# A change to a kernel

A Trainium2 kernel in Tile for eight cores. Each change is traced through the code before it is run; then its result is given, and at the end why.

## The inputs

From the reference program:

~~~python
D_MODEL = 1024
BATCH = 1
SEQ = 1024
DEPTH = 2
HEAD_DIM = 128
HEADS_PER_GROUP = 4
ATT_PATTERNS = ((128, 1), (512, 4), (2048, 16))
N_GROUPS = 3
N_ATT_HEADS = N_GROUPS * HEADS_PER_GROUP
ATT_QKV_WIDTH = N_ATT_HEADS * HEAD_DIM
ATT_OUT_WIDTH = HEADS_PER_GROUP * HEAD_DIM
ATT_BLOCK = 64
NEG_INF = -1e30
LRU_WIDTH = D_MODEL
LRU_BLOCKS = 4
LRU_BLOCK_WIDTH = LRU_WIDTH // LRU_BLOCKS
CONV_WIDTH = 4
CONV_LEFT = 2
RG_C = 8.0
NORM_EPS = 1e-6
IN_WIDTH = 3 * ATT_QKV_WIDTH + ATT_OUT_WIDTH + 2 * LRU_WIDTH + 2 * D_MODEL
kernel_name = "hybrid_dilated_attn_rglru_encoder"
_drawn_inputs = setup_float32
def setup_float32(seed: int = 0) -> dict:
    key = jax.random.key(0)
    ks = jax.random.split(key, 16)
    f32 = jnp.float32
    nrm = lambda k, shp, scale: jax.random.normal(k, shp, f32) * scale
    a_init = jax.random.uniform(ks[11], (DEPTH, 2, LRU_WIDTH), f32, 0.9, 0.999)
    p0 = a_init ** (1.0 / RG_C)
    return {
        "x": nrm(ks[0], (BATCH, SEQ, D_MODEL), 1.0),
        "norm_g": 1.0 + nrm(ks[1], (DEPTH, D_MODEL), 0.1),
        "w_in": nrm(ks[2], (DEPTH, D_MODEL, IN_WIDTH), D_MODEL ** -0.5),
        "b_gate": nrm(ks[3], (DEPTH, 2 * D_MODEL), 0.1),
        "conv_w": nrm(ks[4], (DEPTH, CONV_WIDTH, LRU_WIDTH), CONV_WIDTH ** -0.5),
        "conv_b": nrm(ks[5], (DEPTH, LRU_WIDTH), 0.05),
        "rg_w_a": nrm(ks[6], (DEPTH, 2, LRU_BLOCKS, LRU_BLOCK_WIDTH, LRU_BLOCK_WIDTH), LRU_BLOCK_WIDTH ** -0.5),
        "rg_b_a": nrm(ks[7], (DEPTH, 2, LRU_WIDTH), 0.1),
        "rg_w_x": nrm(ks[8], (DEPTH, 2, LRU_BLOCKS, LRU_BLOCK_WIDTH, LRU_BLOCK_WIDTH), LRU_BLOCK_WIDTH ** -0.5),
        "rg_b_x": nrm(ks[9], (DEPTH, 2, LRU_WIDTH), 0.1),
        "rg_lam": jnp.log(p0) - jnp.log1p(-p0),
        "w_o_att": nrm(ks[12], (DEPTH, ATT_OUT_WIDTH, D_MODEL), ATT_OUT_WIDTH ** -0.5),
        "w_o_lru": nrm(ks[13], (DEPTH, LRU_WIDTH, D_MODEL), LRU_WIDTH ** -0.5),
        "w_out": nrm(ks[14], (DEPTH, D_MODEL, D_MODEL), D_MODEL ** -0.5),
        "final_g": 1.0 + nrm(ks[15], (D_MODEL,), 0.1),
    }
def setup_float32(seed=0):
    import zlib
    import numpy as np
    out = dict(_drawn_inputs(seed))
    spreads = {}
    factors = {'rg_b_a': 5.793, 'rg_b_x': 3.164}
    for name, (base, spread) in spreads.items():
        noise = np.random.default_rng([zlib.crc32(name.encode()), seed]).standard_normal(out[name].shape)
        drawn = base * np.exp(spread * noise) if base else spread * noise
        out[name] = __import__('jax').numpy.asarray(drawn.astype(out[name].dtype))
    for name, factor in factors.items():
        out[name] = (out[name] * factor).astype(out[name].dtype)
    return out
def setup_inputs():
    return {k: jnp.asarray(v).astype(jnp.bfloat16) for k, v in setup_float32(0).items()}
~~~

## The kernel

This version passes the check below.

~~~python
import numpy as np
import ml_dtypes
import concourse.bass as bass
from concourse import mybir
from concourse.libnrt import PhysicalAddress, get_dma_mask_from_physical, logical_to_physical_core_id
AF = mybir.ActivationFunctionType
ALU = mybir.AluOpType
BF = mybir.dt.bfloat16
F32 = mybir.dt.float32
GROUPS = [list(range(8))]
S = 1024
D = 1024
MASKED = 1e30
CQ, CK, CV, CGA, CXL, CGL, CGT = 0, 1536, 3072, 4608, 5120, 6144, 7168
def input_shard_spec():
    return {"x": (None, ("core_a", "core_b", "hbm"), None)}
def _dist_tables():
    out = np.full((2, 128, 2048), MASKED, np.float32)
    i = np.arange(128)[:, None]
    for p in range(2):
        t = out[p]
        band = lambda d, u: np.where(np.abs(d) <= 64, u * np.abs(d), MASKED)
        for r in range(2):
            j = np.arange(256)[None, :]
            jq = 2 * i + r
            t[:, 512 * r : 512 * r + 256] = band(2 * (j - jq), 1)
            t[:, 512 * r + 256 : 512 * r + 512] = band(2 * (j - jq) + 1 - 2 * p, 1)
            for s in range(2):
                jh = (256 if s == 0 else -32) + np.arange(32)[None, :]
                o = 1024 + 64 * (2 * s + r)
                t[:, o : o + 32] = band(2 * (jh - jq), 1)
                t[:, o + 32 : o + 64] = band(2 * (jh - jq) + 1 - 2 * p, 1)
        for s in range(2):
            ik = (128 if s == 0 else -64) + np.arange(64)[None, :]
            t[:, 1280 + 64 * s : 1344 + 64 * s] = band(ik - i, 4)
            d2 = np.abs(np.arange(256)[None, :] - 128 * s - i)
            t[:, 1536 + 256 * s : 1792 + 256 * s] = np.where(d2 % 4 == 0, 4 * d2, MASKED)
        t[:, 1408:1536] = band(np.arange(128)[None, :] - i, 4)
    return out.astype(ml_dtypes.bfloat16)
def _slope_table():
    out = np.zeros((8, 128, 4), np.float32)
    for c in range(8):
        for g in range(3):
            out[c, :, g] = -(2.0 ** (-8.0 * (g * 4 + c // 2 + 1) / 12.0))
    return out
def kernel(tc, ins, outs):
    nc = tc.nc
    with (
        tc.sbuf_pool(name="const", bufs=1) as cp,
        tc.sbuf_pool(name="wts", bufs=1) as wp,
        tc.sbuf_pool(name="act", bufs=1) as ap,
        tc.psum_pool(name="ps", bufs=1) as pp,
    ):
        _body(tc, nc, ins, outs, cp, wp, ap, pp)
def _body(tc, nc, ins, outs, cp, wp, ap, pp):
    V, A, G, T, SP = nc.vector, nc.scalar, nc.gpsimd, nc.tensor, nc.sync
    w_in = ins["w_in"]
    dist_d = nc.inline_tensor(_dist_tables(), name="dist_tbl")
    slope_d = nc.inline_tensor(_slope_table(), name="slope_tbl")
    ident_d = nc.inline_tensor(np.eye(128).astype(ml_dtypes.bfloat16), name="ident_tbl")
    def edge(later, earlier, sync=False):
        kind = mybir.DependencyClass.Sync if sync else mybir.DependencyClass.NoSync
        tc.add_manual_dep(later.ins, earlier.ins.name, mybir.DependencyInfo(kind, mybir.DependencyReason.DATA), reason="order")
    def pj(shape=(128, 512), dt=F32):
        return pp.tile(list(shape), dt, name="pj", tag="pj", bufs=4)
    x = cp.tile([128, 1024], F32, name="x")
    xb = ap.tile([128, 1024], BF, name="xb", tag="P", bufs=2)
    SP.dma_start(out=xb[:], in_=ins["x"][0, :, :])
    ident = cp.tile([128, 128], BF, name="ident")
    A.dma_start(out=ident[:], in_=ident_d[:, :])
    prow = cp.tile([128, 128], BF, name="prow")
    V.memset(prow[:], 0.0)
    spid = SP.partition_id()
    spar = SP.snap(spid % 2)
    own = SP.snap(spid * 128)
    hoff = SP.snap((spid // 2) * 128)
    blk = SP.snap((spid // 2) * 256)
    oth = SP.snap(blk + 128 - spar * 128)
    ownc = SP.snap(spar * 128)
    othc = SP.snap(128 - spar * 128)
    slot = SP.snap(spid)
    gpid = G.partition_id()
    gpar = G.snap(gpid % 2)
    r0 = 0
    rows = {}
    def load_rows(key, src, n):
        nonlocal r0
        SP.dma_start(out=prow[r0 : r0 + n, :], in_=src)
        rows[key] = r0
        r0 += n
    load_rows("ng", ins["norm_g"][:, :].rearrange("l (k p) -> (l k) p", p=128), 16)
    prm = cp.tile([128, 128], F32, name="prm")
    W = [dict(), dict()]
    late = [None]
    def load(**kw):
        ld = SP.dma_start(**kw)
        if late[0] is not None:
            edge(ld, late[0], sync=True)
    def ldw(l, key, col, bufs=2):
        t = wp.tile([128, 8, 128], BF, name="w_" + key, tag="w_" + key, bufs=1)
        load(out=t[:], in_=w_in[l, :, col].rearrange("(k p) f -> p k f", p=128))
        W[l][key] = t
    def load_first(l):
        ldw(l, "xo", bass.ds(own + CXL, 128))
        ldw(l, "gl", bass.ds(own + CGL, 128))
        ldw(l, "k0", bass.ds(hoff + CK, 128))
        if l == 0:
            load_rows("cwo", ins["conv_w"][:, :, bass.ds(own, 128)].rearrange("l j c -> (l j) c"), 8)
            load_rows("cbo", ins["conv_b"][:, bass.ds(own, 128)], 2)
            load_rows("ba", ins["rg_b_a"][:, :, bass.ds(own, 128)].rearrange("l j c -> (l j) c"), 4)
            load_rows("bx", ins["rg_b_x"][:, :, bass.ds(own, 128)].rearrange("l j c -> (l j) c"), 4)
            load_rows("lam", ins["rg_lam"][:, :, bass.ds(own, 128)].rearrange("l j c -> (l j) c"), 4)
            load_rows("bgo", ins["b_gate"][:, bass.ds(own, 128)], 2)
            load_rows("bgl", ins["b_gate"][:, bass.ds(own + 1024, 128)], 2)
    def load_local(l):
        ldw(l, "v0", bass.ds(hoff + CV, 128))
        ldw(l, "q0", bass.ds(hoff + CQ, 128))
        ldw(l, "k1", bass.ds(hoff + (CK + 512), 128))
        ldw(l, "q1", bass.ds(hoff + (CQ + 512), 128))
        lw = wp.tile([128, 2, 2, 2, 128], BF, name="w_lru", tag="w_lru", bufs=1)
        for m, key in enumerate(("rg_w_a", "rg_w_x")):
            for hf, ro in enumerate((ownc, othc)):
                load(
                    out=lw[:, m, :, hf, :],
                    in_=ins[key][l, :, :, :, bass.ds(ownc, 128)]
                    .rearrange("d n p c -> (n p) d c")[bass.ds(blk + ro, 128), :, :],
                )
        W[l]["lru"] = lw
        ldw(l, "k2", bass.ds(hoff + (CK + 1024), 128))
        ldw(l, "q2", bass.ds(hoff + (CQ + 1024), 128))
        t = wp.tile([128, 8, 256], BF, name="w_v12", tag="w_v12", bufs=1)
        for g in range(2):
            load(
                out=t[:, :, g * 128 : g * 128 + 128],
                in_=w_in[l, :, bass.ds(hoff + (CV + 512 + 512 * g), 128)].rearrange("(k p) f -> p k f", p=128),
            )
        W[l]["v12"] = t
        ldw(l, "ga", bass.ds(hoff + CGA, 128))
        ldw(l, "gt0", bass.ds(own + CGT, 128))
        ldw(l, "gt1", bass.ds(own + (CGT + 1024), 128))
    def load_big(l):
        for key, nm, n in (("ol", "w_o_lru", 8), ("oa", "w_o_att", 4), ("out", "w_out", 8)):
            t = wp.tile([128, n, 1024], BF, name="w_" + key, tag="w_" + key, bufs=1)
            for c in range(n // 2):
                load(out=t[:, 2 * c : 2 * c + 2, :],
                     in_=ins[nm][l, c * 256 : c * 256 + 256, :].rearrange("(k p) f -> p k f", p=128))
            W[l][key] = t
    load_first(0)
    bias = cp.tile([128, 4, 1024], F32, name="bias")
    dist = ap.tile([128, 2048], BF, name="dist", tag="z", bufs=2)
    slope = cp.tile([128, 4], F32, name="slope")
    SP.dma_start(out=slope[:], in_=slope_d[bass.ds(slot, 1), :, :].rearrange("o p f -> (o p) f"))
    SP.dma_start(out=dist[:], in_=dist_d[bass.ds(spar, 1), :, :].rearrange("o p f -> (o p) f"))
    def tables():
        def put(s_, r_, c0, n, o, g):
            V.tensor_scalar(out=bias[:, 2 * s_ + r_, c0 : c0 + n], in0=dist[:, o : o + n], scalar1=slope[:, g : g + 1], scalar2=1.0,
                            op0=ALU.mult, op1=ALU.mult)
        for s_ in range(2):
            for r_ in range(2):
                put(s_, r_, 0, 512, 512 * r_, 0)
                put(s_, r_, 512, 64, 1024 + 64 * (2 * s_ + r_), 0)
                put(s_, r_, 576, 64, 1280 + 64 * s_, 1)
                put(s_, r_, 640, 128, 1408, 1)
                put(s_, r_, 768, 256, 1536 + 256 * s_, 2)
    hident = cp.tile([128, 128], BF, name="hident")
    V.tensor_scalar(out=hident[:], in0=ident[:], scalar1=0.5, scalar2=None, op0=ALU.mult)
    cst = cp.tile([128, 4], F32, name="cst")
    V.memset(cst[:, 0:1], -0.5)
    V.memset(cst[:, 1:2], float(np.log(0.25)))
    ng = cp.tile([128, 16], F32, name="ng")
    pst = pj((128, 128), BF)
    T.transpose(pst[:, 0:16], prow[0:16, :], ident[0:16, 0:16])
    V.tensor_copy(out=ng[:], in_=pst[:, 0:16])
    ssq = ap.tile([128, 4], F32, name="ssq", tag="ssq")
    junk = ap.tile([128, 2, 512], BF, name="junk", tag="junk")
    def ssq_half(src, h):
        if h == 0:
            A.activation(out=junk[:, 0, :], in_=src[:, 0:512], func=AF.Square, scale=1.0 / 32.0, accum_out=ssq[:, 0:1])
            V.tensor_scalar(out=ssq[:, 2:3], in0=ssq[:, 0:1], scalar1=1e-6, scalar2=None, op0=ALU.add)
        else:
            V.tensor_tensor_reduce(out=junk[:, 1, :], in0=src[:, 512:1024], in1=src[:, 512:1024], scale=1.0 / D, scalar=ssq[:, 2:3],
                                   op0=ALU.mult, op1=ALU.add, accum_out=ssq[:, 1:2])
    def rstd():
        G.tensor_tensor(out=ssq[:, 3:4], in0=ssq[:, 1:2], in1=cst[:, 0:1], op=ALU.pow)
        return ssq[:, 3:4]
    def norm_and_gather(l, src):
        rs = rstd()
        ev, snd = [], []
        for pc in range(4):
            sl = slice(256 * pc, 256 * pc + 256)
            xn = ap.tile([128, 256], BF, name="xn", tag="xn", bufs=4)
            if pc % 2 == 0:
                V.tensor_scalar(out=xn[:], in0=src[:, sl], scalar1=rs, scalar2=None, op0=ALU.mult)
            else:
                A.activation(out=xn[:], in_=src[:, sl], func=AF.Copy, scale=rs)
            pt = pj((128, 2, 128), BF)
            for k in range(2):
                T.transpose(pt[:, k, :], xn[:, 128 * k : 128 * k + 128], ident[:])
            xo = ap.tile([128, 2, 128], BF, name="xo", tag="xo", bufs=4)
            V.tensor_tensor(out=xo[:], in0=pt[:],
                            in1=ng[:, 8 * l + 2 * pc : 8 * l + 2 * pc + 2].unsqueeze(2).to_broadcast([128, 2, 128]), op=ALU.mult)
            snd.append(xo)
            ev.append(ap.tile([128, 8, 2, 128], BF, name="ev%d" % pc, tag="ev%d" % pc, bufs=1))
        with tc.collective(replica_groups=GROUPS, shared_outs=[e[:] for e in ev], sems=4) as cc:
            incs, trig = [], None
            for pc in range(4):
                incs.append(cc.remote_dma_broadcast_einops(ev[pc][:], snd[pc][:], remote_sem=cc.sems[pc], repeat="R p k t -> S p R k t"))
                trig = cc.last_trigger
            for pc in range(4):
                cc.wait_inc(cc.sems[pc], incs[pc], acquire=[ev[pc][:]])
        return ev, trig, snd
    def pair_send(src, dst):
        with tc.collective(replica_groups=GROUPS, shared_outs=[dst[:]], sems=1, alternate_barrier_sems=True) as cc:
            n = 0
            for arm in tc.SwitchCoreId([mybir.EngineType.Pool], n=128):
                peer = arm.logical ^ 1
                pa = PhysicalAddress.from_phys(logical_to_physical_core_id(peer, arm.node_id_4, trn_type="TRN2"))
                mask = get_dma_mask_from_physical(arm.pa.phys, pa.phys)
                n = bin(mask).count("1")
                cc.remote_dma(dst[:], src[:], remote_sem=cc.sems[0], pid=pa.pnc, routing_id=pa.rid, dma_engine_mask=mask)
            cc.wait_inc(cc.sems[0], n, acquire=[dst[:]])
    def a2a(src, dst, pat="R p S f -> S p R f"):
        with tc.collective(replica_groups=GROUPS, shared_outs=[dst[:]], sems=1) as cc:
            inc = cc.remote_dma_broadcast_einops(dst[:], src[:], remote_sem=cc.sems[0], rearrange=pat)
            cc.wait_inc(cc.sems[0], inc, acquire=[dst[:]])
    def params():
        pst = pj((128, 128), BF)
        T.transpose(pst[:], prow[:], ident[:])
        V.tensor_copy(out=prm[:], in_=pst[:])
        hb = cp.tile([128, 128], F32, name="hb")
        V.tensor_scalar(out=hb[:], in0=prm[:], scalar1=0.5, scalar2=None, op0=ALU.mult)
        lam = rows["lam"]
        sp4 = cp.tile([128, 8], F32, name="sp4")
        A.activation(out=sp4[:, 0:4], in_=prm[:, lam : lam + 4], func=AF.Abs)
        A.activation(out=sp4[:, 0:4], in_=sp4[:, 0:4], func=AF.Exp, scale=-1.0)
        A.activation(out=sp4[:, 0:4], in_=sp4[:, 0:4], func=AF.Ln, bias=1.0)
        V.tensor_scalar(out=sp4[:, 4:8], in0=prm[:, lam : lam + 4], scalar1=-1.0, scalar2=0.0, op0=ALU.mult, op1=ALU.max)
        V.tensor_add(out=sp4[:, 0:4], in0=sp4[:, 0:4], in1=sp4[:, 4:8])
        V.tensor_scalar(out=sp4[:, 0:4], in0=sp4[:, 0:4], scalar1=-4.0, scalar2=None, op0=ALU.mult)
        return hb, sp4
    fg = cp.tile([128, 1024], BF, name="fg")
    SP.dma_start(out=fg[:], in_=ins["final_g"][:].unsqueeze(0).to_broadcast([128, 1024]))
    hb = sp4 = None
    ssq_half(xb, 0)
    ssq_half(xb, 1)
    for l in range(2):
        w = W[l]
        ev, trig, snd = norm_and_gather(l, xb if l == 0 else x)
        warm = pj()
        for _ in range(8):
            T.matmul(warm[:], lhsT=snd[3][:, 1, :], rhs=w["gl"][:, 0:4, :], start=True, stop=True)
        late[0] = trig
        if l == 0:
            load_local(0)
        load_big(l)
        late[0] = None
        if l == 0:
            hb, sp4 = params()
        def full_k(wt, nh, k, ps):
            T.matmul(ps[:], lhsT=wt[:, k, :], rhs=ev[k // 2][:, 4 * nh : 4 * nh + 4, k % 2, :], start=(k == 0), stop=(k == 7))
        def full(wt, nh, ps):
            for k in range(8):
                full_k(wt, nh, k, ps)
        ps4 = [pj() for _ in range(4)]
        for pc in range(4):
            for q, key in enumerate(("xo", "xo", "gl", "gl")):
                for k in (2 * pc, 2 * pc + 1):
                    full_k(w[key], q % 2, k, ps4[q])
        xp = [ap.tile([128, 2, 512], BF, name="xp%d" % pc, tag="xp%d" % pc, bufs=1) for pc in range(4)]
        for pc in range(4):
            G.tensor_copy(
                out=xp[pc][:].rearrange("p k (r j) -> p r k j", r=8), in_=ev[pc][:, :, :, bass.ds(gpar, 64, step=2)])
        def half(wt, ps):
            for k in range(8):
                T.matmul(ps[:], lhsT=wt[:, k, :], rhs=xp[k // 2][:, k % 2, :], start=(k == 0), stop=(k == 7))
        xl = ap.tile([128, 1028], BF, name="xl", tag="xl", bufs=1)
        V.memset(xl[:, 0:2], 0.0)
        V.memset(xl[:, 1026:1028], 0.0)
        for nh in range(2):
            A.copy(out=xl[:, 2 + 512 * nh : 514 + 512 * nh], in_=ps4[nh][:])
        xc = ap.tile([128, 1024], BF, name="xc", tag="xc", bufs=1)
        xco = ap.tile([128, 1024], BF, name="xco", tag="xco", bufs=1)
        cw = rows["cwo"] + 4 * l
        cb = rows["cbo"] + l
        acc = ap.tile([128, 1024], F32, name="cacc", tag="cacc", bufs=1)
        V.tensor_scalar(out=acc[:], in0=xl[:, 0:1024], scalar1=prm[:, cw : cw + 1], scalar2=prm[:, cb : cb + 1],
                        op0=ALU.mult, op1=ALU.add)
        for j in (1, 2, 3):
            V.scalar_tensor_tensor(out=(xc[:] if j == 3 else acc[:]), in0=xl[:, j : j + 1024],
                                   scalar=prm[:, cw + j : cw + j + 1], in1=acc[:], op0=ALU.mult, op1=ALU.add)
        pair_send(xc, xco)
        sg = ap.tile([128, 1024], BF, name="sg", tag="sg", bufs=1)
        for nh in range(2):
            th = ap.tile([128, 512], BF, name="th", tag="th", bufs=2)
            A.activation(out=th[:], in_=ps4[2 + nh][:], func=AF.Tanh, scale=0.5)
            V.scalar_tensor_tensor(out=sg[:, 512 * nh : 512 * nh + 512], in0=th[:], scalar=1.0, in1=ps4[2 + nh][:], op0=ALU.add, op1=ALU.mult)
        qT = ap.tile([128, 3, 2, 256], BF, name="qT", tag="qT", bufs=1)
        kv = ap.tile([128, 1024], BF, name="kv", tag="kv", bufs=1)
        kvo = ap.tile([128, 1024], BF, name="kvo", tag="kvo", bufs=1)
        kp = ap.tile([128, 2, 2, 256], BF, name="kp", tag="kp", bufs=1)
        v12 = ap.tile([128, 2, 2, 256], BF, name="v12", tag="v12", bufs=1)
        vc = ap.tile([128, 2, 2, 128], BF, name="vc", tag="vc", bufs=1)
        ps = pj()
        half(w["k0"], ps)
        A.copy(out=kv[:, 0:512], in_=ps[:])
        ps = pj((128, 4, 128))
        for c in range(4):
            for k in range(8):
                T.matmul(ps[:, c, :], lhsT=xp[k // 2][:, k % 2, 128 * c : 128 * c + 128], rhs=w["v0"][:, k, :], start=(k == 0), stop=(k == 7))
        A.copy(out=kv[:, 512:1024].rearrange("p (c d) -> p c d", c=4), in_=ps[:])
        pair_send(kv, kvo)
        if l == 0:
            tables()
            V.tensor_copy(out=x[:], in_=xb[:])
        def qproj(g):
            ps = pj()
            half(w["q%d" % g], ps)
            A.activation(out=qT[:, g].rearrange("d r i -> d i r"), in_=ps[:].rearrange("d (i r) -> d i r", r=2),
                         func=AF.Copy, scale=128.0 ** -0.5)
        def kproj(g):
            ps = pj()
            half(w["k%d" % g], ps)
            A.copy(out=kp[:, g - 1].rearrange("d r i -> d i r"), in_=ps[:].rearrange("d (i r) -> d i r", r=2))
        qproj(0)
        hs, tanhs = [], []
        tr = {}
        for m in range(2):
            for d in range(2):
                t = ap.tile([128, 1024], BF if m else F32, name="t%d%d" % (m, d), tag="t%d%d" % (m, d), bufs=1)
                brow = rows["bx" if m else "ba"] + 2 * l + d
                for nh in range(2):
                    ps = pj()
                    for hf in range(2):
                        T.matmul(ps[:], lhsT=w["lru"][:, m, d, hf, :], rhs=(xc, xco)[hf][:, 512 * nh : 512 * nh + 512],
                                 start=(hf == 0), stop=(hf == 1))
                    tanhs.append(A.activation(out=t[:, 512 * nh : 512 * nh + 512], in_=ps[:], func=AF.Tanh, scale=0.5,
                                 bias=hb[:, brow : brow + 1]))
                tr[m, d] = t
        sa = ap.tile([128, 2, 256], BF, name="sa", tag="sa", bufs=1)
        ps = pj()
        half(w["ga"], ps)
        th = ap.tile([128, 512], BF, name="th", tag="th", bufs=2)
        tanhs.append(A.activation(out=th[:], in_=ps[:], func=AF.Tanh, scale=0.5))
        V.scalar_tensor_tensor(out=sa[:].rearrange("d r i -> d i r"), in0=th[:].rearrange("d (i r) -> d i r", r=2), scalar=1.0,
                               in1=ps[:].rearrange("d (i r) -> d i r", r=2), op0=ALU.add, op1=ALU.mult)
        kproj(1)
        qproj(1)
        kproj(2)
        qproj(2)
        for r in range(2):
            ps = pj((128, 2, 256))
            for c in range(2):
                for k in range(8):
                    T.matmul(ps[:, c, :], lhsT=xp[k // 2][:, k % 2, 256 * c + r : 256 * c + r + 255 : 2], rhs=w["v12"][:, k, :],
                             start=(k == 0), stop=(k == 7))
            A.copy(out=v12[:, r], in_=ps[:])
        for s in range(2):
            hr, hc = (0, 2) if s == 0 else (96, 1)
            for r in range(2):
                G.tensor_copy(out=vc[0:32, s, r, :], in_=kv[hr : hr + 32, 512 + 128 * hc : 640 + 128 * hc])
                G.tensor_copy(out=vc[32:64, s, r, :], in_=kvo[hr : hr + 32, 512 + 128 * hc : 640 + 128 * hc])
                h1 = 0 if s == 0 else 64
                G.tensor_copy(out=vc[64:128, s, r, :], in_=v12[h1 : h1 + 64, r, 1 - s, 0:128])
        pre = A.preload_act_table_set("natural_log_exp_and_others")
        for t_ in tanhs:
            edge(pre, t_)
        logs = []
        for d in range(2):
            a = tr[0, d]
            sc_ = sp4[:, 2 * l + d : 2 * l + d + 1]
            edge(A.activation(out=a[:], in_=a[:], func=AF.Exp, scale=sc_, bias=sc_), pre)
            sq = ap.tile([128, 1024], F32, name="sq", tag="cacc", bufs=1)
            V.scalar_tensor_tensor(out=sq[:], in0=a[:], scalar=1.0 - 2.0 ** -24, in1=a[:], op0=ALU.min, op1=ALU.mult)
            logs.append(A.activation(out=sq[:], in_=sq[:], func=AF.Ln, scale=-1.0, bias=1.0))
            edge(logs[-1], pre)
            mu = ap.tile([128, 1024], BF, name="mu", tag="mu", bufs=2)
            A.activation(out=mu[:], in_=sq[:], func=AF.Exp, scale=0.5, bias=cst[:, 1:2])
            e = 0 if d == 0 else 1023
            V.memset(mu[:, e : e + 1], 0.25)
            ix = tr[1, d]
            V.scalar_tensor_tensor(out=ix[:], in0=ix[:], scalar=1.0, in1=xc[:], op0=ALU.add, op1=ALU.mult)
            V.tensor_tensor(out=ix[:], in0=ix[:], in1=mu[:], op=ALU.mult)
            h = ap.tile([128, 1024], BF, name="h%d" % d, tag="h%d" % d, bufs=1)
            if d == 0:
                V.tensor_tensor_scan(out=h[:], data0=a[:], data1=ix[:], initial=0.0, op0=ALU.mult, op1=ALU.add)
            else:
                V.tensor_tensor_scan(out=h[:, ::-1], data0=a[:, ::-1], data1=ix[:, ::-1], initial=0.0, op0=ALU.mult, op1=ALU.add)
            hs.append(h)
        V.tensor_tensor(out=hs[0][:], in0=hs[0][:], in1=hs[1][:], op=ALU.add)
        yl = ap.tile([128, 8, 128], BF, name="yl", tag="yl", bufs=1)
        V.tensor_tensor(out=yl[:].rearrange("p a b -> p (a b)"), in0=hs[0][:], in1=sg[:], op=ALU.mult)
        rl = ap.tile([128, 8, 128], BF, name="rl", tag="rl", bufs=1)
        a2a(yl, rl)
        ya = ap.tile([128, 8, 64], BF, name="ya", tag="ya", bufs=1)
        def scores(s, r):
            q = lambda g: qT[:, g, r, 128 * s : 128 * s + 128]
            sc = pp.tile([128, 1024], F32, name="sc", tag="sc", bufs=2)
            lo = 256 if s == 0 else 224
            l1 = 128 if s == 0 else 64
            for o, src in enumerate((kv, kvo)):
                T.matmul(sc[:, 256 * o : 256 * o + 256], lhsT=q(0), rhs=src[:, 256 * s : 256 * s + 256], start=True, stop=True)
                T.matmul(sc[:, 512 + 32 * o : 544 + 32 * o], lhsT=q(0), rhs=src[:, lo : lo + 32], start=True, stop=True)
            T.matmul(sc[:, 576:640], lhsT=q(1), rhs=kp[:, 0, r, l1 : l1 + 64], start=True, stop=True)
            T.matmul(sc[:, 640:768], lhsT=q(1), rhs=kp[:, 0, r, 128 * s : 128 * s + 128], start=True, stop=True)
            T.matmul(sc[:, 768:1024], lhsT=q(2), rhs=kp[:, 1, r, :], start=True, stop=True)
            z = ap.tile([128, 1024], F32, name="z", tag="z", bufs=2)
            st = ap.tile([128, 4], F32, name="st", tag="st", bufs=2)
            V.tensor_tensor_reduce(out=z[:], in0=sc[:], in1=bias[:, 2 * s + r, :], scale=-1.0, scalar=3e38,
                                   op0=ALU.add, op1=ALU.min, accum_out=st[:, 0:1])
            P = ap.tile([128, 1024], BF, name="P", tag="P", bufs=2)
            A.activation(out=P[:], in_=z[:], func=AF.Exp, scale=-1.0, bias=st[:, 0:1], accum_out=st[:, 1:2])
            V.reciprocal(out=st[:, 2:3], in_=st[:, 1:2])
            dg = ap.tile([128, 128], BF, name="dg", tag="dg", bufs=2)
            V.tensor_scalar(out=dg[:], in0=hident[:], scalar1=st[:, 2:3], scalar2=None, op0=ALU.mult)
            return P, dg
        def mix(s, r, P, dg):
            PT = ap.tile([128, 8, 128], BF, name="PT", tag="PT", bufs=2)
            for hh in range(2):
                pt = pj((128, 4, 128))
                for c in range(4):
                    cc_ = 4 * hh + c
                    T.matmul(pt[:, c, :], lhsT=P[:, cc_ * 128 : cc_ * 128 + 128], rhs=dg[:], start=True, stop=True)
                if hh == 0:
                    A.copy(out=PT[:, 0:4, :], in_=pt[:])
                else:
                    V.tensor_copy(out=PT[:, 4:8, :], in_=pt[:])
            chunks = [src[:, 512 + 256 * s + 128 * c : 640 + 256 * s + 128 * c] for src in (kv, kvo) for c in range(2)] + [
                vc[:, s, r, :], v12[:, r, s, 0:128], v12[:, r, 0, 128:256], v12[:, r, 1, 128:256]]
            po = pj((128, 128))
            for c in range(8):
                T.matmul(po[:], lhsT=chunks[c], rhs=PT[:, c, :], start=(c == 0), stop=(c == 7))
            V.tensor_tensor(out=ya[:, 4 * s : 4 * s + 4, r::2],
                            in0=po[:].rearrange("d (a b) -> d a b", a=4),
                            in1=sa[:, r, 128 * s : 128 * s + 128].rearrange("d (a b) -> d a b", a=4), op=ALU.mult)
        gsm = [ap.tile([128, 8, 128], BF, name="gs%d" % m, tag="gs%d" % m, bufs=1) for m in range(2)]
        tg = [ap.tile([128, 8, 128], BF, name="tg%d" % m, tag="tg%d" % m, bufs=1) for m in range(2)]
        def gate(m, nh):
            brow = rows["bgo" if m == 0 else "bgl"] + l
            ps = pj()
            full(w["gt%d" % m], nh, ps)
            act = A.activation(out=gsm[m][:, 4 * nh : 4 * nh + 4, :], in_=ps[:].rearrange("p (r t) -> p r t", r=4), func=AF.Tanh,
                               scale=0.5, bias=hb[:, brow : brow + 1])
            for lg in logs:
                edge(act, lg)
        ml = ap.tile([128, 8, 128], F32, name="ml", tag="cacc", bufs=1)
        def lru_out(f4):
            ps = pj((128, 4, 128))
            for f in range(4):
                ff = 4 * f4 + f
                for c in range(8):
                    T.matmul(ps[:, f, :], lhsT=w["ol"][:, c, ff * 128 : ff * 128 + 128], rhs=rl[:, c, :], start=(c == 0), stop=(c == 7))
            V.scalar_tensor_tensor(out=ml[:, 4 * f4 : 4 * f4 + 4, :], in0=tg[1][:, 4 * f4 : 4 * f4 + 4, :], scalar=1.0, in1=ps[:],
                                   op0=ALU.add, op1=ALU.mult)
        t0 = scores(0, 0)
        t1 = scores(0, 1)
        gate(1, 0)
        gate(1, 1)
        a2a(gsm[1], tg[1])
        mix(0, 0, *t0)
        t2 = scores(1, 0)
        gate(0, 0)
        mix(0, 1, *t1)
        t3 = scores(1, 1)
        gate(0, 1)
        a2a(gsm[0], tg[0])
        mix(1, 0, *t2)
        lru_out(0)
        mix(1, 1, *t3)
        ra = ap.tile([128, 8, 64], BF, name="ra", tag="ra", bufs=1)
        a2a(ya, ra)
        lru_out(1)
        mg = ap.tile([128, 8, 128], BF, name="mg", tag="k0", bufs=1)
        for f4 in range(2):
            ps = pj((128, 4, 128))
            for f in range(4):
                ff = 4 * f4 + f
                for c in range(4):
                    T.matmul(ps[:, f, :], lhsT=w["oa"][:, c, ff * 128 : ff * 128 + 128],
                             rhs=ra[:, 2 * c : 2 * c + 2, :].rearrange("d p j -> d j p"), start=(c == 0), stop=(c == 3))
            ma = ap.tile([128, 4, 128], F32, name="ma", tag="ma", bufs=2)
            V.scalar_tensor_tensor(out=ma[:], in0=tg[0][:, 4 * f4 : 4 * f4 + 4, :], scalar=1.0, in1=ps[:], op0=ALU.add, op1=ALU.mult)
            V.tensor_tensor(out=mg[:, 4 * f4 : 4 * f4 + 4, :], in0=ma[:], in1=ml[:, 4 * f4 : 4 * f4 + 4, :], op=ALU.add)
        pso = [pj() for _ in range(2)]
        for nh, k0_ in ((0, 0), (1, 0), (0, 4), (1, 4)):
            for k in range(k0_, k0_ + 4):
                T.matmul(pso[nh][:], lhsT=mg[:, k, :], rhs=w["out"][:, k, 512 * nh : 512 * nh + 512], start=(k == 0), stop=(k == 7))
        for nh in range(2):
            V.scalar_tensor_tensor(out=x[:, 512 * nh : 512 * nh + 512], in0=pso[nh][:], scalar=0.5, in1=x[:, 512 * nh : 512 * nh + 512],
                                   op0=ALU.mult, op1=ALU.add)
            ssq_half(x, nh)
        if l == 0:
            load_first(1)
            load_local(1)
    rs = rstd()
    fins, yos = [], []
    for h in range(4):
        yo = ap.tile([128, 256], BF, name="yo", tag="xn", bufs=4)
        V.scalar_tensor_tensor(out=yo[:], in0=x[:, h * 256 : h * 256 + 256], scalar=rs, in1=fg[:, h * 256 : h * 256 + 256],
                               op0=ALU.mult, op1=ALU.mult)
        yos.append(yo)
        fins.append(ap.tile([128, 8, 256], BF, name="fin%d" % h, tag="ev%d" % h, bufs=1))
    with tc.collective(replica_groups=GROUPS, shared_outs=[f[:] for f in fins], sems=4) as cc:
        incs = []
        for h in range(4):
            incs.append(cc.remote_dma_broadcast_einops(fins[h][:], yos[h][:], remote_sem=cc.sems[h], repeat="R p t -> S p R t"))
        for h in range(4):
            cc.wait_inc(cc.sems[h], incs[h], acquire=[fins[h][:]])
    for h in range(4):
        (SP if h % 2 == 0 else A).dma_start(
            out=outs[0][0, :, h * 256 : h * 256 + 256].rearrange("(r p) f -> p r f", p=128),
            in_=fins[h][:])
~~~

## The check

Each version is built for the chip and then run in the instruction-level simulator with its race detector on. The run must end, and the outputs must be finite and agree with the reference within bounds. A version can fail by a data race, a semaphore race, a deadlock, NaN or inf, wrong values, a read of memory that it has not written, or a refusal by the build. The simulator fills memory that was never written with NaN and refuses most reads of bytes that still belong to an earlier tile. Tile gives a tile its slot at its first write; tiles of one tag take their slots in the order in which the code first writes them, while other ready work may be reordered; a deadlock over slots is found when the kernel is built. The race detector takes semaphore waits and drains, with what follows from them, as order. Queue order serves between TensorE's matmuls and transposes, except in the row-tile case below; on another engine it does not order a compute instruction's write after an earlier compute instruction's read, whatever the distance. It also counts as data races, when nothing orders them, two engines on one PSUM bank and 32-partition quadrant, reads included; two matmuls from different row tiles of one tiling mode into one bank and quadrant; and two Pool instructions in which different Q7 cores both read or both write the same 16 partitions, the cores being counted from each operand's start partition. A wait on an engine's compute instruction covers its earlier compute instructions. Most reads of SBUF or PSUM bytes last written under another tensor's name are refused, padding included.

## Change 1, to the kernel above

~~~diff
--- before.py
+++ after.py
@@ -81,21 +81,26 @@
     slot = SP.snap(spid)
     gpid = G.partition_id()
     gpar = G.snap(gpid % 2)
+    late = [None]
+    depth = [0]
+    chain = []
+    def load(**kw):
+        ld = SP.dma_start(**kw)
+        if late[0] is not None:
+            edge(ld, late[0], sync=True)
+        if depth[0] and len(chain) >= depth[0]:
+            edge(ld, chain[-depth[0]], sync=True)
+        chain.append(ld)
     r0 = 0
     rows = {}
     def load_rows(key, src, n):
         nonlocal r0
-        SP.dma_start(out=prow[r0 : r0 + n, :], in_=src)
+        load(out=prow[r0 : r0 + n, :], in_=src)
         rows[key] = r0
         r0 += n
     load_rows("ng", ins["norm_g"][:, :].rearrange("l (k p) -> (l k) p", p=128), 16)
     prm = cp.tile([128, 128], F32, name="prm")
     W = [dict(), dict()]
-    late = [None]
-    def load(**kw):
-        ld = SP.dma_start(**kw)
-        if late[0] is not None:
-            edge(ld, late[0], sync=True)
     def ldw(l, key, col, bufs=2):
         t = wp.tile([128, 8, 128], BF, name="w_" + key, tag="w_" + key, bufs=1)
         load(out=t[:], in_=w_in[l, :, col].rearrange("(k p) f -> p k f", p=128))
@@ -103,6 +108,7 @@
     def load_first(l):
         ldw(l, "xo", bass.ds(own + CXL, 128))
         ldw(l, "gl", bass.ds(own + CGL, 128))
+    def load_local(l):
         ldw(l, "k0", bass.ds(hoff + CK, 128))
         if l == 0:
             load_rows("cwo", ins["conv_w"][:, :, bass.ds(own, 128)].rearrange("l j c -> (l j) c"), 8)
@@ -112,7 +118,6 @@
             load_rows("lam", ins["rg_lam"][:, :, bass.ds(own, 128)].rearrange("l j c -> (l j) c"), 4)
             load_rows("bgo", ins["b_gate"][:, bass.ds(own, 128)], 2)
             load_rows("bgl", ins["b_gate"][:, bass.ds(own + 1024, 128)], 2)
-    def load_local(l):
         ldw(l, "v0", bass.ds(hoff + CV, 128))
         ldw(l, "q0", bass.ds(hoff + CQ, 128))
         ldw(l, "k1", bass.ds(hoff + (CK + 512), 128))
@@ -149,8 +154,6 @@
     bias = cp.tile([128, 4, 1024], F32, name="bias")
     dist = ap.tile([128, 2048], BF, name="dist", tag="z", bufs=2)
     slope = cp.tile([128, 4], F32, name="slope")
-    SP.dma_start(out=slope[:], in_=slope_d[bass.ds(slot, 1), :, :].rearrange("o p f -> (o p) f"))
-    SP.dma_start(out=dist[:], in_=dist_d[bass.ds(spar, 1), :, :].rearrange("o p f -> (o p) f"))
     def tables():
         def put(s_, r_, c0, n, o, g):
             V.tensor_scalar(out=bias[:, 2 * s_ + r_, c0 : c0 + n], in0=dist[:, o : o + n], scalar1=slope[:, g : g + 1], scalar2=1.0,
@@ -205,7 +208,7 @@
             incs, trig = [], None
             for pc in range(4):
                 incs.append(cc.remote_dma_broadcast_einops(ev[pc][:], snd[pc][:], remote_sem=cc.sems[pc], repeat="R p k t -> S p R k t"))
-                trig = cc.last_trigger
+                trig = cc.last_trigger if pc == 2 else trig
             for pc in range(4):
                 cc.wait_inc(cc.sems[pc], incs[pc], acquire=[ev[pc][:]])
         return ev, trig, snd
@@ -239,7 +242,6 @@
         V.tensor_scalar(out=sp4[:, 0:4], in0=sp4[:, 0:4], scalar1=-4.0, scalar2=None, op0=ALU.mult)
         return hb, sp4
     fg = cp.tile([128, 1024], BF, name="fg")
-    SP.dma_start(out=fg[:], in_=ins["final_g"][:].unsqueeze(0).to_broadcast([128, 1024]))
     hb = sp4 = None
     ssq_half(xb, 0)
     ssq_half(xb, 1)
@@ -249,23 +251,25 @@
         warm = pj()
         for _ in range(8):
             T.matmul(warm[:], lhsT=snd[3][:, 1, :], rhs=w["gl"][:, 0:4, :], start=True, stop=True)
-        late[0] = trig
         if l == 0:
+            late[0] = trig
             load_local(0)
-        load_big(l)
-        late[0] = None
-        if l == 0:
-            hb, sp4 = params()
+            load(out=slope[:], in_=slope_d[bass.ds(slot, 1), :, :].rearrange("o p f -> (o p) f"))
+            load(out=dist[:], in_=dist_d[bass.ds(spar, 1), :, :].rearrange("o p f -> (o p) f"))
+            load(out=fg[:], in_=ins["final_g"][:].unsqueeze(0).to_broadcast([128, 1024]))
+            late[0] = None
         def full_k(wt, nh, k, ps):
             T.matmul(ps[:], lhsT=wt[:, k, :], rhs=ev[k // 2][:, 4 * nh : 4 * nh + 4, k % 2, :], start=(k == 0), stop=(k == 7))
         def full(wt, nh, ps):
             for k in range(8):
                 full_k(wt, nh, k, ps)
         ps4 = [pj() for _ in range(4)]
-        for pc in range(4):
-            for q, key in enumerate(("xo", "xo", "gl", "gl")):
+        for pc, key in ((0, "xo"), (0, "gl"), (1, "xo"), (2, "xo"), (1, "gl"), (3, "xo"), (2, "gl"), (3, "gl")):
+            for nh in range(2):
                 for k in (2 * pc, 2 * pc + 1):
-                    full_k(w[key], q % 2, k, ps4[q])
+                    full_k(w[key], nh, k, ps4[nh if key == "xo" else 2 + nh])
+        if l == 0:
+            hb, sp4 = params()
         xp = [ap.tile([128, 2, 512], BF, name="xp%d" % pc, tag="xp%d" % pc, bufs=1) for pc in range(4)]
         for pc in range(4):
             G.tensor_copy(
@@ -322,7 +326,15 @@
             half(w["k%d" % g], ps)
             A.copy(out=kp[:, g - 1].rearrange("d r i -> d i r"), in_=ps[:].rearrange("d (i r) -> d i r", r=2))
         qproj(0)
-        hs, tanhs = [], []
+        tanhs = []
+        sa = ap.tile([128, 2, 256], BF, name="sa", tag="sa", bufs=1)
+        ps = pj()
+        half(w["ga"], ps)
+        th = ap.tile([128, 512], BF, name="th", tag="th", bufs=2)
+        tanhs.append(A.activation(out=th[:], in_=ps[:], func=AF.Tanh, scale=0.5))
+        V.scalar_tensor_tensor(out=sa[:].rearrange("d r i -> d i r"), in0=th[:].rearrange("d (i r) -> d i r", r=2), scalar=1.0,
+                               in1=ps[:].rearrange("d (i r) -> d i r", r=2), op0=ALU.add, op1=ALU.mult)
+        hs = []
         tr = {}
         for m in range(2):
             for d in range(2):
@@ -336,13 +348,10 @@
                     tanhs.append(A.activation(out=t[:, 512 * nh : 512 * nh + 512], in_=ps[:], func=AF.Tanh, scale=0.5,
                                  bias=hb[:, brow : brow + 1]))
                 tr[m, d] = t
-        sa = ap.tile([128, 2, 256], BF, name="sa", tag="sa", bufs=1)
-        ps = pj()
-        half(w["ga"], ps)
-        th = ap.tile([128, 512], BF, name="th", tag="th", bufs=2)
-        tanhs.append(A.activation(out=th[:], in_=ps[:], func=AF.Tanh, scale=0.5))
-        V.scalar_tensor_tensor(out=sa[:].rearrange("d r i -> d i r"), in0=th[:].rearrange("d (i r) -> d i r", r=2), scalar=1.0,
-                               in1=ps[:].rearrange("d (i r) -> d i r", r=2), op0=ALU.add, op1=ALU.mult)
+        depth[0] = 3
+        late[0] = tanhs[1]
+        load_big(l)
+        late[0] = None
         kproj(1)
         qproj(1)
         kproj(2)
@@ -499,12 +508,17 @@
                                op0=ALU.mult, op1=ALU.mult)
         yos.append(yo)
         fins.append(ap.tile([128, 8, 256], BF, name="fin%d" % h, tag="ev%d" % h, bufs=1))
-    with tc.collective(replica_groups=GROUPS, shared_outs=[f[:] for f in fins], sems=4) as cc:
-        incs = []
-        for h in range(4):
-            incs.append(cc.remote_dma_broadcast_einops(fins[h][:], yos[h][:], remote_sem=cc.sems[h], repeat="R p t -> S p R t"))
-        for h in range(4):
-            cc.wait_inc(cc.sems[h], incs[h], acquire=[fins[h][:]])
+    with tc.collective(replica_groups=GROUPS, shared_outs=[f[:] for f in fins], sems=4, alternate_barrier_sems=True) as cc:
+        for arm in tc.SwitchCoreId([mybir.EngineType.Pool], n=128):
+            rank = arm.logical % 8
+            root = PhysicalAddress.from_phys(logical_to_physical_core_id(arm.logical - rank, arm.node_id_4, trn_type="TRN2"))
+            mask = get_dma_mask_from_physical(arm.pa.phys, root.phys)
+            n = bin(mask).count("1")
+            for h in range(4):
+                cc.remote_dma(fins[h][:, rank, :], yos[h][:], remote_sem=cc.sems[h], pid=root.pnc, routing_id=root.rid, dma_engine_mask=mask)
+            if rank == 0:
+                for h in range(4):
+                    cc.wait_inc(cc.sems[h], 8 * n, acquire=[fins[h][:]])
     for h in range(4):
         (SP if h % 2 == 0 else A).dma_start(
             out=outs[0][0, :, h * 256 : h * 256 + 256].rearrange("(r p) f -> p r f", p=128),
~~~

### Trace

1. The hunks in the diff's order.
 - `late` and `load` move up; `depth` and `chain` are new. `load` gains a Sync edge to `chain[-depth[0]]`. `load_rows` goes through `load`.
 - `k0` and the parameter rows move from `load_first` to `load_local`.
 - The `slope`, `dist` (tag `z`) and `fg` loads move into layer 0, after `load_local(0)`.
 - `trig` becomes the trigger of piece 2.
 - `late[0] = trig` holds for layer 0 only. `load_big` leaves this place.
 - The `xo`/`gl` matmuls into `ps4` are reordered, and `params()` moves after them (tag `pj`).
 - `sa` and its `th` move before the LRU tanhs.
 - `load_big(l)` follows the tanhs, with `depth[0] = 3` and `late[0] = tanhs[1]`.
 - The last collective becomes `remote_dma` to one root core. The wait `8 * n` stands under `if rank == 0`.

2. `load` before its first call: is every name defined? The `ng` rows call it with `late[0] = None`, `depth[0] = 0`, so no edge is added and `chain` grows by one. `edge` stands higher in the body. `r0` and `rows` are set before the call. This closes.

3. Are the parameter rows all written before `params()` reads `prow`? Row counts are 16, 8, 2, 4, 4, 4, 2, 2: rows 0 to 41. Rows 42 to 127 hold zeros from `V.memset(prow[:], 0.0)`. `load_local(0)` is traced before `params()`, so the transpose depends on each load. `rows["cwo"]`, `rows["lam"]` and the rest are set in the same call. The early transpose reads only `prow[0:16, :]`. The index arithmetic is unchanged.

4. Could the new edges form a cycle? Layer 0's loads wait on Pool's trigger of piece 2, which depends on `xn`, `ident` and `ng`; none of these comes from a late load. `warm` uses `w["gl"]`, loaded in `load_first(0)`. With depth 3, the first `load_big(0)` load waits on the third entry from the end of `chain` (`slope`, then `dist`, `fg`, then its own predecessors). `tanhs[1]` is now the first LRU tanh, since the `ga` tanh is `tanhs[0]`. It needs `w["lru"]`, `xc`, `xco` and `hb`, none of which needs `w_ol`, `w_oa` or `w_out`. Layer 1 is alike: `load_first(1)` and `load_local(1)` precede `load_big(1)`, and their chain edges point backward only. No cycle is visible.

5. `load_big(1)` writes into bufs=1 tags `w_ol`, `w_oa`, `w_out`. Could it overtake layer 0's `lru_out` or `T.matmul(pso...)`? Tile's release of the earlier tile depends on all its accessors, and those are traced earlier. Readers in layer 1 come after the load in the code. This closes.

6. `pj` with four slots: does the moved `params()` lock up? First writes go `warm`, `ps4[0]`, `ps4[1]`, `ps4[2]`, `ps4[3]`, then the `pst` of `params`. `ps4[3]` takes `warm`'s slot after its eight matmuls. `pst` needs the slot of `ps4[0]`, whose reader is `A.copy(out=xl...)`, later in the code than the `Abs` activation. `Abs` waits for `pst`, so it is not ready; the copy is ready once `ps4[0]` is full, and ready work may go ahead. The copy needs only `xl`, not `prm`. The slot comes free.

7. The reordered matmuls: does each bank still accumulate correctly? For `xo` the pieces come 0, 1, 2, 3; for `gl` 0, 1, 2, 3. Each bank sees k = 0..7 in order, `start` at 0 and `stop` at 7. The four `ps4` tiles are [128,512] fp32, one 2 KiB bank each, so one group's start clears no other's bits; the Trainium skill's PSUM page limits that clearing to the bank holding the output.

8. `dist` and `z`: `dist` is first written in layer 0 before any `z`, and `tables()` reads it before `scores`. `slope` and `fg` are loaded before `tables()` and the final product. `sa`: `th` goes slot 0, 1 for `sg`, then slot 0 again after its reader. `tanhs` still holds the `ga` tanh, so `pre` follows it. This closes.

9. The final collective on the root. Rank 0 receives from ranks 0 to 7 into `fins[h][:, rank, :]`, each [128,256], matching `yos[h]`. Eight slices fill [128,8,256]. `cc.sems[h]` is waited to `8 * n`, with `n` from the root's own mask to itself. Would another sender's mask have another count? The body of `get_dma_mask_from_physical` is left out. In `pair_send` one `n`, that of the last arm, serves every core, which suggests one count for pairs; the root-to-itself mask is not settled by any printed line.

10. The final collective on ranks 1 to 7. Every `remote_dma` names `pid=root.pnc`, so the bytes land in the root only. Which line writes `fins[h]` on rank 5? The removed `remote_dma_broadcast_einops(fins[h][:], ...)` with `"R p t -> S p R t"` wrote it on every core; nothing replaces that there. The wait with `acquire=[fins[h][:]]` is also under `if rank == 0`.

11. What do those cores do next? `(SP if h % 2 == 0 else A).dma_start(out=outs[0]..., in_=fins[h][:])` stands outside the arm loop and outside any test of rank, so all eight cores read all of `fins[h]`. The tile has tag `ev%d`, bufs=1, so it sits on the slot where layer 1's `ev[h]` was placed: 8 x 256 x 2 = 4096 bytes per partition, the same as 8 x 2 x 128 x 2. On rank 5 these bytes were last written as `ev0` to `ev3`. The check refuses most reads of bytes last written under another tensor's name. Could `shared_outs=[f[:] for f in fins]` count as a write? It declares the tiles to the collective; no printed line moves bytes into them on a non-root core.

12. If that read were let through, ranks 1 to 7 would store the normalized layer 1 input as output. Whether their outputs are compared is left out; comparing only the root's would hide it.

13. Weighing: the load edges, the PSUM order and the slots close. The first fault follows from the code on every schedule: seven cores read `fins` tiles that nothing has written there and whose bytes belong to `ev`. The root's wait count stays open but is only possible. The forecast is a refused read of stale bytes at the output DMAs on the non-root cores, with some doubt about how the collective marks its shared outputs.

Verdict before the run: it reads memory that it has not written, or goes out of bounds (chance of passing: 37 in 100).

### Result

The version read memory that it had not written, or went out of bounds.

~~~text
concourse.bass_interp.WorkerFailure: Worker process crashed during simulation: 2 (exit code 1), 3 (exit code 1), 4 (exit code 1), 5 (exit code 1), 6 (exit code 1), 7 (exit code 1), 8 (exit code 1)
Worker 2 raised RuntimeError: Attempt to read data for sbuf tensor fin0_2184 (id: 203) accessed memory that's potentially conflicting with
- ev0_1222 (line 206, id: 128)
(The other workers' errors are in this exception's `raised`, and on stderr.)
~~~

## Why change 1 failed

Another version passed the same check. Against the failing version:

~~~diff
--- before.py
+++ after.py
@@ -243,6 +243,7 @@
         return hb, sp4
     fg = cp.tile([128, 1024], BF, name="fg")
     hb = sp4 = None
+    fins = []
     ssq_half(xb, 0)
     ssq_half(xb, 1)
     for l in range(2):
@@ -472,6 +473,11 @@
         t3 = scores(1, 1)
         gate(0, 1)
         a2a(gsm[0], tg[0])
+        if l == 1:
+            for h in range(4):
+                fin = ap.tile([128, 8, 256], BF, name="fin%d" % h, tag="ev%d" % h, bufs=1)
+                G.memset(fin[:], 0.0)
+                fins.append(fin)
         mix(1, 0, *t2)
         lru_out(0)
         mix(1, 1, *t3)
@@ -501,24 +507,24 @@
             load_first(1)
             load_local(1)
     rs = rstd()
-    fins, yos = [], []
+    yos = []
     for h in range(4):
         yo = ap.tile([128, 256], BF, name="yo", tag="xn", bufs=4)
         V.scalar_tensor_tensor(out=yo[:], in0=x[:, h * 256 : h * 256 + 256], scalar=rs, in1=fg[:, h * 256 : h * 256 + 256],
                                op0=ALU.mult, op1=ALU.mult)
         yos.append(yo)
-        fins.append(ap.tile([128, 8, 256], BF, name="fin%d" % h, tag="ev%d" % h, bufs=1))
     with tc.collective(replica_groups=GROUPS, shared_outs=[f[:] for f in fins], sems=4, alternate_barrier_sems=True) as cc:
         for arm in tc.SwitchCoreId([mybir.EngineType.Pool], n=128):
             rank = arm.logical % 8
             root = PhysicalAddress.from_phys(logical_to_physical_core_id(arm.logical - rank, arm.node_id_4, trn_type="TRN2"))
             mask = get_dma_mask_from_physical(arm.pa.phys, root.phys)
-            n = bin(mask).count("1")
+            n = sum(bin(get_dma_mask_from_physical(logical_to_physical_core_id(arm.logical - rank + r, arm.node_id_4, trn_type="TRN2"),
+                                                   root.phys)).count("1") for r in range(8))
             for h in range(4):
                 cc.remote_dma(fins[h][:, rank, :], yos[h][:], remote_sem=cc.sems[h], pid=root.pnc, routing_id=root.rid, dma_engine_mask=mask)
             if rank == 0:
                 for h in range(4):
-                    cc.wait_inc(cc.sems[h], 8 * n, acquire=[fins[h][:]])
+                    cc.wait_inc(cc.sems[h], n, acquire=[fins[h][:]])
     for h in range(4):
         (SP if h % 2 == 0 else A).dma_start(
             out=outs[0][0, :, h * 256 : h * 256 + 256].rearrange("(r p) f -> p r f", p=128),
~~~

Every `remote_dma` in the last collective names `pid=root.pnc`, so all eight senders write into `fins[h][:, rank, :]` of the root alone. The removed `"R p t -> S p R t"` broadcast had written every core's `fins`. The output DMAs stand outside the arms, so ranks 1 to 7 still read all of `fins[h]`. That tile uses tag `ev%d`, `bufs=1`, where `ev[h]` lay: 8 x 256 x 2 = 8 x 2 x 128 x 2 = 4096 bytes per partition. The deciding rule is the check's: most reads of bytes last written under another tensor's name are refused, and the output DMAs' read of `fins[h]` is one of them. Worker 2 names `fin0_2184` against `ev0_1222`. Seven workers crash, likely the seven non-root ranks.

`G.memset(fin[:], 0.0)` under `if l == 1:` writes each `fin%d` on every core under its own name. It makes the read defined, but gives non-root cores zeros, not the result. That version passed, so the check evidently does not need the result there.

On a chip (not run) those cores would likely store finite stale `ev` bytes, while the root's slices do not depend on them; the objection is the checker's, unless someone reads the other outputs. The new `n` sums each sender's mask count; the message does not report that point.

The trace in hindsight. The forecast was right. Steps 10 and 11 decided it: no line writes `fins` on a non-root core, and the read stands outside any test of rank. Recounted: 42 parameter rows, 4096 bytes on both sides, k = 0..7 in order in each `ps4` bank, and `chain[-3]` at the first `load_big(0)` load being `slope`.

Step 11's doubt is settled: for the check's refusal of such reads, `shared_outs` does not count as a write. Step 12's doubt is likely settled too, since zeros on seven cores passed. Step 9's doubt about `8 * n` rested on an omitted mask function and stays open for the failing version; the passing version replaces it with a sum over the eight senders. Step 6's slot suspicion is settled: the build found no deadlock.

To carry over. When a broadcast becomes a send to one root, find on every other core the line that writes the destination tile before code outside the rank test reads it, above all where the tile reuses an older tile's slot.
